# A change to a kernel

A Trainium2 kernel in Tile. Each change is traced through the code before it is run; then its result is given, and at the end why.

## The inputs

From the reference program:

~~~python
D_MODEL = 1024
BATCH = 1
SEQ = 256
DEPTH = 2
N_MIXERS = 2
N_CONV_LAYERS = (DEPTH + 1) // 2
N_ATTN_LAYERS = DEPTH // 2
N_HEADS = 16
HEAD_DIM = D_MODEL // N_HEADS
MOBA_BLOCK = 256
MOBA_TOP_K = 3
Q_CHUNK = 64
CONV_WIDTH = 31
D_FF = 4 * D_MODEL
N_MOD = 6
EPS = 1e-6
kernel_name = "hybrid_conv_moba_adaln_trunk"
_drawn_inputs = setup_inputs
def setup_inputs(seed: int = 0) -> dict:
    key = jax.random.key(seed)
    ks = iter(jax.random.split(key, 32))
    nrm = lambda shape, s: jax.random.normal(next(ks), shape, jnp.float32) * s
    D = D_MODEL
    return {
        "x": nrm((BATCH, SEQ, D), 1.0),
        "c": nrm((BATCH, D), 1.0),
        "ada_w": nrm((DEPTH, D, N_MOD * D), 0.5 * D ** -0.5),
        "ada_b": nrm((DEPTH, N_MOD * D), 0.02),
        "mix_norm_g": 1.0 + nrm((DEPTH, D), 0.1),
        "mlp_norm_g": 1.0 + nrm((DEPTH, D), 0.1),
        "conv_w_in": nrm((N_CONV_LAYERS, D, 2 * D), D ** -0.5),
        "conv_b_in": nrm((N_CONV_LAYERS, 2 * D), 0.02),
        "conv_dw": nrm((N_CONV_LAYERS, CONV_WIDTH, D), CONV_WIDTH ** -0.5),
        "conv_dw_b": nrm((N_CONV_LAYERS, D), 0.02),
        "conv_ln_g": 1.0 + nrm((N_CONV_LAYERS, D), 0.1),
        "conv_ln_b": nrm((N_CONV_LAYERS, D), 0.02),
        "conv_w_out": nrm((N_CONV_LAYERS, D, D), D ** -0.5),
        "conv_b_out": nrm((N_CONV_LAYERS, D), 0.02),
        "attn_w_qkv": nrm((N_ATTN_LAYERS, D, 3 * D), D ** -0.5),
        "attn_q_norm_g": 1.0 + nrm((N_ATTN_LAYERS, HEAD_DIM), 0.1),
        "attn_k_norm_g": 1.0 + nrm((N_ATTN_LAYERS, HEAD_DIM), 0.1),
        "attn_w_o": nrm((N_ATTN_LAYERS, D, D), D ** -0.5),
        "mlp_w1": nrm((DEPTH, D, D_FF), D ** -0.5),
        "mlp_w2": nrm((DEPTH, D_FF, D), D_FF ** -0.5),
    }
def setup_inputs(seed=0):
    import zlib
    import numpy as np
    out = dict(_drawn_inputs(seed))
    spreads = {}
    factors = {'conv_b_in': 8.0,
     'conv_dw_b': 7.632,
     'conv_ln_b': 8.0,
     'conv_b_out': 8.0,
     'attn_q_norm_g': 8.0,
     'attn_k_norm_g': 6.435}
    for name, (base, spread) in spreads.items():
        noise = np.random.default_rng([zlib.crc32(name.encode()), seed]).standard_normal(out[name].shape)
        drawn = base * np.exp(spread * noise) if base else spread * noise
        out[name] = __import__('jax').numpy.asarray(drawn.astype(out[name].dtype))
    for name, factor in factors.items():
        out[name] = (out[name] * factor).astype(out[name].dtype)
    return out
~~~

## The kernel

This version passes the check below. Parts that the changes do not touch are left out, as marked.

~~~python
from contextlib import ExitStack
import concourse.bass as bass
import concourse.tile as tile
from concourse import mybir
from concourse.masks import make_identity
from concourse._compat import with_exitstack
F32 = mybir.dt.float32
F32R = mybir.dt.float32r
I32 = mybir.dt.int32
AF = mybir.ActivationFunctionType
OP = mybir.AluOpType
AX = mybir.AxisListType
P = 128
S = 256
D = 1024
KT = D // P
FF = 4096
H = 16
DH = 64
TAPS = 31
EPS = 1e-6
NE = S + 2
PE_CONV = (2, 3, 4, 5, 6, 7)
DVE_CONV = (0, 1)
@with_exitstack
def trunk(ctx, tc, x, c, ada_w, ada_b, mix_g, mlp_g, w_in, b_in, dw, dw_b, ln_g, ln_b, w_out, b_out,
# ... lines 27 to 30 left out
    const = ctx.enter_context(tc.tile_pool(name="const", bufs=1))
    wp = ctx.enter_context(tc.tile_pool(name="wp", bufs=3))
    work = ctx.enter_context(tc.tile_pool(name="work", bufs=3))
    small = ctx.enter_context(tc.tile_pool(name="small", bufs=4))
    mmp = ctx.enter_context(tc.tile_pool(name="mmp", bufs=4, space=bass.MemoryType.PSUM))
    axp = ctx.enter_context(tc.tile_pool(name="axp", bufs=3, space=bass.MemoryType.PSUM))
    dram = ctx.enter_context(tc.tile_pool(name="dram", bufs=6, space=bass.MemoryType.DRAM))
    def aux(name):
        return axp.tile([P, 512], F32, name=name, tag="ax")
    def held(name):
        return axp.tile([P, 512], F32, name=name, tag="a1", bufs=1)
    def mm_bank(name):
        return mmp.tile([P, 512], F32, name=name, tag="mm")
    clock = [0]
    later = []
    behind = []
    def at(d, f):
        later.append((clock[0] + d, f))
    def tick():
        clock[0] += 1
        due = [x for x in later if x[0] <= clock[0]]
        later[:] = [x for x in later if x[0] > clock[0]]
        for _, f in sorted(due, key=lambda x: x[0]):
            f()
    def drain():
        while later:
            tick()
    def aside(n):
        for _ in range(min(n, len(behind))):
            behind.pop(0)()
    cctx = ExitStack()
    cp = cctx.enter_context(tc.tile_pool(name="conv", bufs=1))
    sp = cctx.enter_context(tc.tile_pool(name="start", bufs=1))
    kctx = ExitStack()
    kp_ = kctx.enter_context(tc.tile_pool(name="keep", bufs=4))
    ident = const.tile([P, P], F32, name="ident")
    make_identity(nc, ident)
    VEC, cols, box = {}, {}, {}
    def v128(ap):
        return ap.rearrange("l (n p) -> (l n) p", p=P)
    def stage(name, parts, eng):
        rows = sp.tile([P, P], F32, name=name + "r")
        at_ = 0
        for nm, ap, n in parts:
            if ap.shape[-1] == P:
                eng.dma_start(rows[at_:at_ + n, :], ap)
            else:
                for h in range(2):
                    eng.dma_start(rows[at_:at_ + 1, h * DH:(h + 1) * DH], ap)
            VEC[nm] = (name, at_)
            at_ += n
        return rows[:at_]
    def stage_t(name, rows):
        n = rows.shape[0]
        ps = aux("vt")
        pe.transpose(ps[:, :n], rows, ident[:n, :n])
        cols[name] = const.tile([P, n], F32, name=name)
        dve.tensor_copy(cols[name], ps[:, :n])
    def warm_up(n):
        ps = aux("wu")
        for _ in range(n):
            pe.matmul(ps[:, :P], ident, ident, start=True, stop=True)
    def V(name, i=0, n=1):
        t, at_ = VEC[name]
        return cols[t][:, at_ + i:at_ + i + n]
    rows_a = stage("va", [("c", v128(c), 8)], sy)
    xt = sp.tile([P, 2 * 1152], F32, name="xt", tag="xt")[:, :2 * D].rearrange("p (t d) -> p t d", t=2)
    sc0 = wp.tile([P, 2048], F32, name="raw", bufs=5)
    sy.dma_start(sc0, ada_w[0, :, D:D + 256].rearrange("(k p) n -> p k n", p=P))
    for t in range(2):
        sy.dma_start(xt[:, t], x[0, t * P:(t + 1) * P, :])
    warm = small.tile([P, 1], F32, name="warm")
    dve.memset(warm, 0.0)
    act.activation(warm, warm, AF.Sigmoid)
    rows_b = stage("vb", [("mix", v128(mix_g), 16), ("adab", v128(ada_b), 96)], act)
    cond = const.tile([P, KT, 32], F32, name="cond")
    dve.memset(cond, 0.0)
    stage_t("va", rows_a)
    csig = small.tile([P, KT], F32, name="csig")
    act.activation(csig, V("c", 0, KT), AF.Sigmoid)
    dve.tensor_mul(cond[:, :, 0], V("c", 0, KT), csig)
    warm_up(8)
    stage_t("vb", rows_b)
    warm_up(0)
    ones2 = const.tile([P, P], F32, name="ones2")
    pool.memset(ones2, 1.0 / S)
    ones1 = const.tile([P, 1], F32, name="ones1")
    pool.memset(ones1, 1.0)
    onesD = const.tile([P, 1], F32, name="onesD")
    pool.memset(onesD, 1.0 / D)
    hsel = const.tile([P, 32], F32, name="hsel")
# ... lines 122 to 124 left out
    xT = const.tile([P, KT, S], F32, name="xT")
    xh = const.tile([P, KT, NE], F32R, name="xh")
    xl = const.tile([P, KT, NE], F32R, name="xl")
    pool.memset(xh[:, :, S:].bitcast(F32), 0.0)
    pool.memset(xl[:, :, S:].bitcast(F32), 0.0)
    rs_ext = const.tile([P, NE], F32, name="rs_ext")
    pool.memset(rs_ext, 1.0)
    mod = const.tile([P, 2, 6, KT], F32, name="mod")
    gm = const.tile([P, 2, 2, KT], F32, name="gm")
    ones32 = const.tile([P, 32], F32, name="ones32")
    pool.memset(ones32, 1.0)
    sel4 = const.tile([P, 4], F32, name="sel4")
    sel = const.tile([P, 32], F32, name="sel")
    pool.tensor_copy(sel4, ident[:, 0:P:32])
    def rsqrt(v, n):
        y = small.tile([P, 16], F32, name="rsq_y", tag="rsq_y")[:, :n]
        t = small.tile([P, 16], F32, name="rsq_t", tag="rsq_t")[:, :n]
        i = small.tile([P, 16], I32, name="rsq_i", tag="rsq_i")[:, :n]
        dve.tensor_scalar(i, v.bitcast(I32), 1, None, op0=OP.logical_shift_right)
        dve.tensor_scalar(y.bitcast(I32), i, -1.0, float(0x5F3759DF), op0=OP.mult, op1=OP.add)
        for _ in range(3):
            dve.tensor_mul(t, y, y)
            dve.scalar_tensor_tensor(t, t, -0.5, v, op0=OP.mult, op1=OP.mult)
            dve.scalar_tensor_tensor(y, t, 1.5, y, op0=OP.add, op1=OP.mult)
        return y
    def raw():
        return wp.tile([P, 2048], F32, name="raw", bufs=5)
    def load(src, into=None):
        r = raw() if into is None else into
        box["load"] = sy.dma_start(r, src).ins
        return r
    def split(r, pool_kt=3, parts=1):
        wh = wp.tile([P, 2048], F32R, name="wh")
        wl = wp.tile([P, 2048], F32R, name="wl")
        n = 2048 // parts
        for a in range(0, 2048, n):
            act.copy(wh[:, a:a + n], r[:, a:a + n])
            m = a + n - 256 * pool_kt
            if m > a:
                dve.tensor_sub(wl[:, a:m], r[:, a:m], wh[:, a:m].bitcast(F32))
            if pool_kt:
                pool.tensor_tensor(wl[:, m:a + n], r[:, m:a + n], wh[:, m:a + n].bitcast(F32), op=OP.subtract)
        return wh, wl
    def kmajor(src):
        return src.rearrange("(k p) n -> p k n", p=P)
    def mm3(ps, wh, wl, ah, al, start, stop, **kw):
        pe.matmul(ps, wh, ah, start=start, stop=False, **kw)
        pe.matmul(ps, wh, al, start=False, stop=False, **kw)
        pe.matmul(ps, wl, ah, start=False, stop=stop, **kw)
        tick()
    def ada_store(l, v, i0, n, ps):
        m = mod[:, l, v, i0:i0 + n]
        b = V("adab", 48 * l + 8 * v + i0, n)
        if len(ps.shape) == 3:
            dve.tensor_add(m.rearrange("p (a b) -> p a b", a=ps.shape[1]), ps,
                           b.rearrange("p (a b) -> p a b", a=ps.shape[1]))
        else:
            dve.tensor_add(m, ps, b)
        if v in (1, 4):
            g = V("mix" if v == 1 else "mlp", 8 * l + i0, n)
            dve.scalar_tensor_tensor(gm[:, l, v // 4, i0:i0 + n], m, 1.0, g, op0=OP.add, op1=OP.mult)
    def ada_q(l, v, q, r):
        r = r.rearrange("p (k n) -> p k n", k=KT)
        ps = aux("ada")
        for k in range(KT):
            g = k % 4
            pe.matmul(ps[32 * g:32 * g + 32, 0:256], cond[:, k, :], r[:, k, :], start=(k < 4), stop=(k >= 4),
                      tile_position=(0, 32 * g), skip_group_check=True)
        rs = work.tile([P, 256], F32, name="ada_s", bufs=2)
        act.copy(rs, ps[:, :256])
        def fin():
            pc = aux("adac")
            for i in range(2):
                pe.matmul(pc[:, i:i + 1], rs[:, i * P:(i + 1) * P], ones1, start=True, stop=True)
            ada_store(l, v, 2 * q, 2, pc[:, :2])
        return fin
    def gemv4(ps, vec32, r, first, last):
        for g in range(4):
            pe.matmul(ps[32 * g:32 * g + 32, 0:256], vec32, r[:, 256 * g:256 * g + 256], start=first, stop=last,
                      tile_position=(0, 32 * g), skip_group_check=True)
    def gemv4_copy(ps):
        rs = work.tile([P, 256], F32, name="ada_s", bufs=2)
        act.copy(rs, ps[:, :256])
        return rs
    def gemv4_cols(rs):
        pc = aux("adac")
        for i in range(2):
            pe.matmul(pc[:, 4 * i:4 * i + 4], rs[:, i * P:(i + 1) * P], sel4, start=True, stop=True)
        return pc[:, :8].rearrange("p (i g) -> p g i", i=2)
    def colsum(vec, put, d=24):
        ps = aux("cs")
        for g in range(4):
            pe.matmul(ps[32 * g:32 * g + 32, 0:256], ones32, vec[:, 256 * g:256 * g + 256], start=True, stop=True,
                      tile_position=(0, 32 * g), skip_group_check=True)
        rs = gemv4_copy(ps)
        at(d, lambda: put(gemv4_cols(rs)))
    ada_ps = {}
    def ada_load(l, v, kp, into=None):
        return load(kmajor(ada_w[l, 2 * kp * P:(2 * kp + 2) * P, v * D:(v + 1) * D]), into)
    def ada_pe(l, v, kp, r, bank=held, js=(0, 1)):
        if kp == 0 and js[0] == 0:
            ada_ps[l, v] = bank("ada")
        for j in js:
            gemv4(ada_ps[l, v], cond[:, 2 * kp + j, :], r[:, 1024 * j:1024 * j + 1024],
                  kp == 0 and j == 0, kp == 3 and j == 1)
        if kp == 3 and js[-1] == 1:
            rs = gemv4_copy(ada_ps[l, v])
            return lambda: ada_store(l, v, 0, KT, gemv4_cols(rs))
    def ada_dve(l, v, kp, d=32, r=None):
        r = ada_load(l, v, kp) if r is None else r
        if kp == 0:
            ada_ps[l, v] = work.tile([P, D], F32, name="ada_a", bufs=2)
        for c0 in (0, 512):
            a = ada_ps[l, v][:, c0:c0 + 512]
            for j in range(2):
                k = 2 * kp + j
                w = r[:, 1024 * j + c0:1024 * j + c0 + 512]
                if k == 0:
                    dve.tensor_scalar(a, w, cond[:, k, 0:1], None, op0=OP.mult)
                else:
                    dve.scalar_tensor_tensor(a, w, cond[:, k, 0:1], a, op0=OP.mult, op1=OP.add)
        def fin():
            colsum(ada_ps[l, v], lambda ps: ada_store(l, v, 0, KT, ps))
        if kp == 3:
            at(d, fin)
    xg = cp.tile([P, 2 * 1152], F32, name="xg")
    xnT = xg[:, :KT * S].rearrange("p (k s) -> p k s", k=KT)
    dq = cp.tile([P, KT, 32], F32, name="dq")
    dwT = cp.tile([P, len(DVE_CONV), TAPS], F32, name="dwT")
    def start_x():
        ins = {}
        for t in range(2):
            for i in range(0, KT, 4):
                ps = aux("xtp")
                for j in range(4):
                    pe.transpose(ps[:, j * P:(j + 1) * P], xt[:, t, (i + j) * P:(i + j + 1) * P], ident)
                ins[i] = (act.copy if i else dve.tensor_copy)(xT[:, i:i + 4, t * P:(t + 1) * P],
                                                              ps.rearrange("p (a b) -> p a b", a=4))
        return ins[0].ins, ins[4].ins
    def token_factors():
        ssq = small.tile([P, 2], F32, name="ssq0")
        for t in range(2):
            act.activation(xg[:, t * D:(t + 1) * D], xt[:, t], AF.Square, accum_out=ssq[:, t:t + 1])
        v0 = small.tile([P, 2], F32, name="v0")
        dve.tensor_scalar(v0, ssq, 1.0 / D, EPS, op0=OP.mult, op1=OP.add)
        r0 = rsqrt(v0, 2)
        def spread():
            ps = aux("r0b")
            for t in range(2):
                pe.transpose(ps[:, t * P:(t + 1) * P], r0[:, t:t + 1].to_broadcast([P, P]), ident)
            dve.tensor_copy(r0x, ps[:, :S])
            for i in range(KT):
                dve.tensor_mul(xnT[:, i, :], xT[:, i, :], r0x)
        at(36, spread)
    def conv_loads():
        Dr = sp.tile([P, D], F32, name="Dr")
        pool.memset(Dr, 0.0)
        for j in range(4):
            sy.dma_start(Dr[32 * j:32 * j + (8 if j < 3 else 7), :], dw[0, j::4, :])
        dwr = sp.tile([TAPS, len(DVE_CONV), P], F32, name="dwr")
        pool.dma_start(dwr, dw[0].rearrange("t (i p) -> t i p", p=P)[:, :len(DVE_CONV), :])
        return Dr, dwr
    def conv_consts(Dr, dwr):
        T = work.tile([P, D], F32, name="Tq", tag="ada_a", bufs=2)
        dve.transpose(T, Dr)
        dve.tensor_copy(dq.rearrange("p a (g q) -> p (a g) q", g=4), T.rearrange("p (n q) -> p n q", q=32)[:, :, :8])
        ps = aux("dwp")
        for i in DVE_CONV:
            pe.transpose(ps[:, TAPS * i:TAPS * (i + 1)], dwr[:, i, :], ident[:TAPS, :TAPS])
        n = len(DVE_CONV)
        dve.tensor_copy(dwT.rearrange("p a b -> p (a b)"), ps[:, :n * TAPS])
    UT, last_sg = {}, []
    def glu(i, psa, psg, ba, bg):
        sg = cp.tile([P, S], F32, name="sg", bufs=3)
        act.activation(sg, psg, AF.Sigmoid, bias=bg)
        last_sg[:] = [sg]
        if i == 5:
            UT[i] = box["vp"].tile([P, 288], F32, name="u5")
        else:
            UT[i] = cp.tile([P, 288], F32, **({"name": "u", "bufs": 3} if i in PE_CONV else {"name": f"u{i}"}))
        pool.memset(UT[i][:, 0:TAPS - 1], 0.0)
        dve.scalar_tensor_tensor(UT[i][:, TAPS - 1:TAPS - 1 + S], psa, ba, sg, op0=OP.add, op1=OP.mult)
        if i in PE_CONV:
            pool.memset(UT[i][:, TAPS - 1 + S:], 0.0)
    GW = {}
    def conv_rep(i):
        n = PE_CONV.index(i)
        if n in (0, 4):
            box["G"] = sp.tile([P, 2 * 1152], F32, name="G2", tag="xt")
        G = (xg if n in (2, 3) else box["G"])[:, 1152 * (n % 2):1152 * (n % 2 + 1)].rearrange("p (g x) -> p g x", g=4)
        W = work.tile([P, D], F32, name="W", tag="ada_a", bufs=2).rearrange("p (g q m) -> p g q m", g=4, q=8)
        pool.tensor_tensor(W, dq[:, i].rearrange("p (g q) -> p g q", g=4)[:, :, :, None].to_broadcast([P, 4, 8, 32]),
                           sel[:, None, None, :].to_broadcast([P, 4, 8, 32]), op=OP.mult)
        for g in range(4):
            ps = aux("rep")
            for r in range(4):
                pe.matmul(ps[32 * r:32 * r + 32, :284], ident[:, 32 * g:32 * g + 32], UT[i][:, r:r + 284],
                          start=True, stop=True, tile_position=(0, 32 * r), skip_group_check=True)
            (act.copy if g % 2 else dve.tensor_copy)(G[:, g, :284], ps[:, :284])
        GW[i] = G, W
    def conv_mm(i, taps, centre=None):
        G, W = GW[i]
        ps = mm_bank("cv")
        for q in range(8):
            for g in range(4):
                pe.matmul(ps[32 * g:32 * g + 32, :S], W[:, g, q, :], G[:, g, 4 * q:4 * q + S],
                          start=(q == 0), stop=(q == 7), tile_position=(0, 32 * g))
        if centre is None:
            act.activation(vT[i], ps[:, :S], AF.Identity, bias=V("dw_b", i))
        else:
            dve.scalar_tensor_tensor(vT[i], ps[:, :S], V("dw_b", i), centre, op0=OP.add, op1=OP.subtract)
            about(i)
        aside(taps)
    def conv_tap(i, t):
        u, v = UT[i], vT[i]
        if t == 0:
            dve.tensor_scalar(v, u[:, 0:S], dwT[:, i, 0:1], V("dw_b", i), op0=OP.mult, op1=OP.add)
        else:
            dve.scalar_tensor_tensor(v, u[:, t:t + S], dwT[:, i, t:t + 1], v, op0=OP.mult, op1=OP.add)
    def load_q(v, q):
        return load(kmajor(ada_w[0, :, v * D + q * 256:v * D + (q + 1) * 256]))
    def load_in(kp, hf):
        r = kp_.tile([P, 2048], F32, name="keep") if hf == 0 else raw()
        for j in range(2):
            sy.dma_start(r[:, 1024 * j:1024 * j + 1024].rearrange("p (a n) -> p a n", a=2),
                         w_in[0, (2 * kp + j) * P:(2 * kp + j + 1) * P, :].rearrange("p (a n) -> p a n", a=2)
                         [:, :, 512 * hf:512 * hf + 512])
        return r
    r0x = sp.tile([P, S], F32, name="r0x")
    def put_h1(i):
        g = gm[:, 0, 0, i:i + 1]
        a = act.activation(xh[:, i, :S], xT[:, i, :], AF.Copy, scale=g)
        b = dve.scalar_tensor_tensor(xl[:, i, :S], xT[:, i, :], g, xh[:, i, :S].bitcast(F32), op0=OP.mult, op1=OP.subtract)
        return a.ins, b.ins
    def put_h2(i):
        h = sp.tile([P, S], F32, name="h", bufs=2)
        act.activation(h, xnT[:, i, :], AF.Identity, bias=mod[:, 0, 0, i:i + 1], scale=gm[:, 0, 0, i:i + 1])
        act.copy(xh[:, i, :S], h)
        dve.tensor_sub(xl[:, i, :S], h, xh[:, i, :S].bitcast(F32))
    def in_mm(kp, wh, wl, outs):
        ns = (0, 4, 1, 5, 2, 6, 3, 7)
        order = [(n, j) for n in ns for j in range(2)] if kp == 3 else [(n, j) for j in range(2) for n in ns]
        for m, (n, j) in enumerate(order):
            i = 2 * kp + j
            o = 1024 * j + n * P
            mm3(outs[n], wh[:, o:o + P], wl[:, o:o + P], xh[:, i, :S], xl[:, i, :S],
                start=(i == 0 and n % 2 == 0), stop=(i == KT - 1), skip_group_check=True)
            if m % 2 == 1:
                aside(1)
    banks = [mm_bank("ci") for _ in range(4)]
    half = [b[:, j * S:(j + 1) * S] for b in banks for j in range(2)]
    rq = {(1, 0): sc0}
    keep = [load_in(0, 0)]
    fin = ada_q(0, 1, 0, rq[1, 0])
    x_ins = start_x()
    fin()
    for i in range(2):
        x_last = put_h1(i)
    pool.tensor_tensor(sel, ident[:, 0:32], ident[:, 32:64], op=OP.add)
    pool.tensor_tensor(sel, sel, ident[:, 64:96], op=OP.add)
    pool.tensor_tensor(sel, sel, ident[:, 96:128], op=OP.add)
    def scale_h(q):
        fin = ada_q(0, 1, q, rq[1, q])
        def go():
            fin()
            for i in (2 * q, 2 * q + 1):
                put_h1(i)
        at(3, go)
    def share(q):
        if q == 0:
            box["sh"] = held("sh")
        for k in (2 * q, 2 * q + 1):
            gemv4(box["sh"], mod[:, 0, 0, k:k + 1].to_broadcast([P, 32]), keep[q][:, 1024 * (k % 2):1024 * (k % 2) + 1024],
                  k == 0, k == KT - 1)
    def shift_h(q):
        fin = ada_q(0, 0, q, rq[0, q])
        def go():
            fin()
            for i in (2 * q, 2 * q + 1):
                put_h2(i)
            at(6, lambda: share(q))
        at(3, go)
    lw = None
    for kp in range(4):
        if kp < 3:
            rq[1, kp + 1] = load_q(1, kp + 1)
            keep.append(load_in(kp + 1, 0))
        else:
            for q in range(3):
                rq[0, q] = load_q(0, q)
            r_h1 = load_in(0, 1)
            rq[0, 3] = load_q(0, 3)
        with tc.issue_after(x_ins[0]), tc.issue_after(x_ins[1]):
            wh, wl = split(keep[kp], 0 if kp < 2 else 3, 2 if kp < 2 else 1)
        if kp < 3:
            at(4, lambda: scale_h(kp + 1))
        else:
            at(4, lambda: shift_h(0))
            at(14, lambda: shift_h(1))
        in_mm(kp, wh, wl, half)
        if kp == 0:
            with tc.issue_after(x_last[0]), tc.issue_after(x_last[1]):
                token_factors()
            rows_c = stage("vc", [("b_in", v128(b_in), 16), ("dw_b", v128(dw_b), 8), ("ln_g", v128(ln_g), 8),
                                  ("ln_b", v128(ln_b), 8), ("b_out", v128(b_out), 8), ("mlp", v128(mlp_g), 16),
                                  ("qn", qn_g, 1), ("kn", kn_g, 1)], pool)
            lw = conv_loads()
    w_h1 = split(r_h1, 3, 2)
    ev = sp.tile([P, 2 * 1152], F32, name="ev", tag="xt")[:, :2 * D].rearrange("p (n s) -> p n s", n=8)
    for b in (0, 2, 1, 3):
        dve.tensor_tensor(ev[:, 2 * b:2 * b + 2, :], banks[b].rearrange("p (a s) -> p a s", a=2),
                          r0x[:, None, :].to_broadcast([P, 2, S]), op=OP.mult)
    banks = [mm_bank("ci") for _ in range(4)]
    half2 = [b[:, j * S:(j + 1) * S] for b in banks for j in range(2)]
    stage_t("vc", rows_c)
    bias0 = const.tile([P, 2, 4], F32, name="bias0")
    vT = {}
    ectx = ExitStack()
    r, r3, r_wo01 = {}, [], []
    def w_out_load(kp):
        return load(kmajor(w_out[0, 2 * kp * P:(2 * kp + 2) * P, :]))
    def early():
        return box["ep"].tile([P, 2048], F32, name="early")
    def shares(pc):
        for a in range(2):
            dve.tensor_add(bias0[:, a].rearrange("p (a b) -> p a b", a=2), pc[:, 2 * a:2 * a + 2],
                           V("b_in", 8 * a, 4).rearrange("p (a b) -> p a b", a=2))
        kctx.close()
        vp = box["vp"] = cctx.enter_context(tc.tile_pool(name="convw", bufs=1))
        vt = vp.tile([P, KT, S], F32, name="vT")
        for i in range(KT):
            vT[i] = vt[:, i, :]
        box["ep"] = ectx.enter_context(tc.tile_pool(name="early", bufs=2))
        r_wo01.extend(w_out_load(kp) for kp in range(2))
        r[2, 0] = ada_load(0, 2, 0)
        r3.append(ada_load(0, 3, 0, early()))
        for i in (0, 1, 2, 3):
            glu(i, ev[:, i, :], ev[:, 4 + i, :], bias0[:, 0, i:i + 1], bias0[:, 1, i:i + 1])
        behind.extend(lambda i=i, t=t: conv_tap(i, t) for i in DVE_CONV for t in range(TAPS))
    at(10, lambda: shift_h(2))
    at(20, lambda: shift_h(3))
    def shares_sum():
        rs = gemv4_copy(box["sh"])
        at(3, lambda: shares(gemv4_cols(rs)))
        at(22, lambda: conv_rep(2))
        at(27, lambda: conv_rep(3))
    at(31, shares_sum)
    for kp in range(4):
        wh, wl = w_h1
        if kp < 3:
            w_h1 = split(load_in(kp + 1, 1), 4, 2)
        in_mm(kp, wh, wl, half2)
        if kp == 0:
            conv_consts(*lw)
    for i in range(4, 8):
        glu(i, half2[i - 4], half2[i], V("b_in", i), V("b_in", 8 + i))
    act.activation(warm, last_sg[0][:, 0:1], AF.Silu)
    wo = [split(t, 5) for t in r_wo01]
    r[2, 1] = ada_load(0, 2, 1)
    fin = {}
    def ada0(v, kp, js=(0, 1)):
        fin[v] = ada_pe(0, v, kp, r[v, kp], js=js)
    vp = box["vp"]
    m0 = vp.tile([P, S], F32, name="m0")
    order = (2, 3, 0, 1, 4, 5, 6, 7)
    lnsq = {}
    def about(i):
        lnsq[i] = vp.tile([P, S], F32, name="sq", bufs=4)
        act.activation(lnsq[i], vT[i], AF.Square)
    def sums(n):
        for z, i in enumerate(order[n:n + 2]):
            for g, src in ((2 * z, vT[i]), (2 * z + 1, lnsq[i])):
                pe.matmul(vps[32 * g:32 * g + 32, :S], ones32, src, start=(n == 0), stop=(n == 6),
                          tile_position=(0, 32 * g), skip_group_check=True)
    for kp in (2, 3):
        r[2, kp] = ada_load(0, 2, kp)
    r3.append(ada_load(0, 3, 1, early()))
    conv_mm(2, 4)
    conv_rep(4)
    conv_mm(3, 4)
    conv_rep(5)
    mps = aux("mean")
    for n in range(2):
        pe.matmul(mps[:, :S], ones2, vT[order[n]], start=(n == 0), stop=(n == 1))
    act.copy(m0, mps[:, :S])
    for kp in range(4):
        r[4, kp] = ada_load(0, 4, kp)
    conv_mm(4, 8, m0)
    conv_rep(6)
    for i in (2, 3):
        dve.tensor_sub(vT[i], vT[i], m0)
        about(i)
    conv_mm(5, 12, m0)
    conv_rep(7)
    aside(100)
    for i in (0, 1):
        b = dve.tensor_sub(vT[i], vT[i], m0)
        about(i)
    with tc.issue_after(b.ins):
        for kp in range(2):
            ada_dve(0, 3, kp, r=r3[kp])
    conv_mm(6, 0, m0)
    for kp in range(3):
        ada0(2, kp)
    vps = mm_bank("var")
    sums(0)
    sums(4)
    conv_mm(7, 0, m0)
    sums(2)
    ada0(2, 3, (0,))
    sums(6)
    rs = gemv4_copy(vps)
    ada0(2, 3, (1,))
    pc = aux("lnc")
    for t in range(2):
        pe.matmul(pc[:, 4 * t:4 * t + 4], rs[:, t * P:(t + 1) * P], sel4, start=True, stop=True)
    ada0(4, 0)
    ada0(4, 1)
    pc = pc[:, :8].rearrange("p (t z m) -> p t z m", t=2, z=2)
    vv = small.tile([P, 2, 2], F32, name="vv")
    dve.tensor_copy(vv, pc[:, :, 0, :])
    dve.tensor_add(vv, vv, pc[:, :, 1, :])
    mean, var = small.tile([P, 2], F32, name="mean"), small.tile([P, 2], F32, name="lnv")
    dve.tensor_scalar(mean, vv[:, :, 0], 1.0 / D, None, op0=OP.mult)
    dve.tensor_scalar(var, vv[:, :, 1], 1.0 / D, EPS, op0=OP.mult, op1=OP.add)
    m2 = small.tile([P, 2], F32, name="m2")
    dve.tensor_mul(m2, mean, mean)
    dve.tensor_sub(var, var, m2)
    rl = rsqrt(var, 2)
    mps = aux("mps")
    for t in range(2):
        pe.transpose(mps[:, t * P:(t + 1) * P], mean[:, t:t + 1].to_broadcast([P, P]), ident)
    mb = vp.tile([P, S], F32, name="mb")
    act.copy(mb, mps[:, :S])
    ada0(4, 2)
    fin[2]()
    rps = aux("rps")
    for t in range(2):
        pe.transpose(rps[:, t * P:(t + 1) * P], rl[:, t:t + 1].to_broadcast([P, P]), ident)
    ada0(4, 3)
    at(2, fin[4])
    ectx.close()
    lp = cctx.enter_context(tc.tile_pool(name="lnout", bufs=1))
    yh = lp.tile([P, KT, S], F32R, name="yh")
    yl = lp.tile([P, KT, S], F32R, name="yl")
    ysplit = {}
    for i in range(KT):
        pool.tensor_tensor(vT[i], vT[i], mb, op=OP.subtract)
        dve.tensor_mul(vT[i], vT[i], rps[:, :S])
        y = vp.tile([P, S], F32, name="sq", bufs=4)
        act.activation(yh[:, i, :], vT[i], AF.Silu, bias=V("ln_b", i), scale=V("ln_g", i))
        act.activation(y, vT[i], AF.Silu, bias=V("ln_b", i), scale=V("ln_g", i))
        ysplit[i] = dve.tensor_sub(yl[:, i, :], y, yh[:, i, :].bitcast(F32))
    act.activation(warm, y[:, 0:1], AF.Exp)
    gqk = const.tile([P, 1], F32, name="gqk")
    dve.scalar_tensor_tensor(gqk, V("qn"), DH ** -0.5, V("kn"), op0=OP.mult, op1=OP.mult)
    def residual_bias():
        gb = small.tile([P, KT], F32, name="gb")
        dve.tensor_mul(gb, mod[:, 0, 2, :], V("b_out", 0, 8))
        for i in range(KT):
            dve.tensor_scalar(xT[:, i, :], xT[:, i, :], gb[:, i:i + 1], None, op0=OP.add)
    at(16, residual_bias)
    wo.append(split(w_out_load(2), 5))
    r3 += [ada_load(0, 3, kp) for kp in (2, 3)]
    for kp in (2, 3):
        with tc.issue_after(ysplit[2 * kp - 4].ins):
            ada_dve(0, 3, kp, 33, r=r3[kp])
    def norm_prep(l, m, i, acc):
        if i == 0:
            act.activation(acc, xT[:, i, :], AF.Square)
        else:
            q = work.tile([P, S], F32, name="nsq")
            act.activation(q, xT[:, i, :], AF.Square)
            (pool if i < 6 else dve).tensor_tensor(acc, acc, q, op=OP.add)
        g = gm[:, l, m, i:i + 1]
        act.activation(xh[:, i, :S], xT[:, i, :], AF.Copy, scale=g)
        dve.scalar_tensor_tensor(xl[:, i, :S], xT[:, i, :], g, xh[:, i, :S].bitcast(F32), op0=OP.mult, op1=OP.subtract)
    def norm_shift(l, v):
        sh = mod[:, l, v, :]
        act.copy(xh[:, :, S], sh)
        dve.tensor_sub(xl[:, :, S], sh, xh[:, :, S].bitcast(F32))
    def norm_scale(acc):
        box = []
        def sums():
            ps = aux("nss")
            for t in range(2):
                pe.matmul(ps[:, t:t + 1], acc[:, t * P:(t + 1) * P], onesD, start=True, stop=True)
            v = small.tile([P, 2], F32, name="nv")
            dve.tensor_scalar(v, ps[:, :2], EPS, None, op0=OP.add)
            box.append(rsqrt(v, 2))
        def spread():
            ps = aux("nrs")
            for t in range(2):
                pe.transpose(ps[:, t * P:(t + 1) * P], box[0][:, t:t + 1].to_broadcast([P, P]), ident)
            dve.tensor_copy(rs_ext[:, :S], ps[:, :S])
        at(17, sums)
        at(36, spread)
    def kouter(src, ah, al, gate, l, m, ready=()):
        banks = [mm_bank("ko") for _ in range(4)]
        o8 = [b[:, j * S:(j + 1) * S] for b in banks for j in range(2)]
        for kp in range(4):
            wh, wl = ready[kp] if kp < len(ready) else split(load(kmajor(src[2 * kp * P:(2 * kp + 2) * P, :])))
            if kp == 3:
                drain()
            nj = [(n, j) for j in range(2) for n in range(8)] if kp < 3 else [(n, j) for n in range(8) for j in range(2)]
            for n, j in nj:
                i = 2 * kp + j
                o = 1024 * j + n * P
                if i == 0:
                    pe.matmul(o8[n], wh[:, o:o + P], ah[:, i, :], start=(n % 2 == 0), stop=False, skip_group_check=True)
                    pe.matmul(o8[n], wl[:, o:o + P], ah[:, i, :], start=False, stop=False, skip_group_check=True)
                    continue
                if i == 1 and n == 0:
                    for q in range(8):
                        pe.matmul(o8[q], wh[:, q * P:(q + 1) * P], al[:, 0, :], start=False, stop=False,
                                  skip_group_check=True)
                        tick()
                mm3(o8[n], wh[:, o:o + P], wl[:, o:o + P], ah[:, i, :], al[:, i, :],
                    start=False, stop=(i == KT - 1), skip_group_check=True)
        acc = work.tile([P, S], F32, name="acc", bufs=2)
# ... lines 645 to 651 left out
    def evict(ps, t):
        dve.tensor_mul(t, ps[:, :NE], rs_ext)
    def six(splits, name, finish):
# ... lines 655 to 658 left out
        for k, f in kf:
            o = 256 * k + P * (f % 2)
            wh, wl = w[f // 2]
            mm3(ps[f][:, :NE], wh[:, o:o + P], wl[:, o:o + P], xh[:, k, :], xl[:, k, :],
                start=(k == 0), stop=(k == KT - 1))
        wh, wl = splits(2)
        for j in range(2):
            ps.append((held, aux)[j](name))
            for k in range(KT):
                o = 256 * k + P * j
                mm3(ps[4 + j][:, :NE], wh[:, o:o + P], wl[:, o:o + P], xh[:, k, :], xl[:, k, :],
                    start=(k == 0), stop=(k == KT - 1))
        for f in range(6):
            finish(ps[f], f)
    def mlp(l, slots):
        def fill():
            for f in slots.pop(0) if slots else ():
                f()
        with tc.tile_pool(name=f"mlp{l}", bufs=1) as mp:
            sh = mp.tile([P, FF // P, S], F32R, name="sh")
            sl = mp.tile([P, FF // P, S], F32R, name="sl")
            def finish(ps, f):
                t = mp.tile([P, NE], F32, name="tx", bufs=3)
                evict(ps, t)
                s = mp.tile([P, S], F32, name="s2", bufs=4)
                act.activation(s, t[:, :S], AF.Relu, bias=t[:, S:S + 1])
                act.activation(sh[:, f, :], s, AF.Square)
                act.activation(s, s, AF.Square)
                dve.tensor_sub(sl[:, f, :], s, sh[:, f, :].bitcast(F32))
            def w1_split(b):
                return split(load(kmajor(w1[l, :, b * 256:(b + 1) * 256])), (4 if b < 3 else 1) if l == 0 else (4 if b < 3 else 0), 2)
            six(w1_split, "m1", finish)
            for _ in range(3):
                fill()
            for b in range(3, FF // 256):
                wh, wl = w1_split(b)
                for j in range(2):
                    f = 2 * b + j
                    ps = mm_bank("m1")
                    for k in range(KT):
                        o = 256 * k + P * j
                        mm3(ps[:, :NE], wh[:, o:o + P], wl[:, o:o + P], xh[:, k, :], xl[:, k, :],
                            start=(k == 0), stop=(k == KT - 1))
                    finish(ps, f)
                fill()
            def put_out(n):
                po = aux("ot")
                for t in range(2):
                    pe.transpose(po[:, t * P:(t + 1) * P], xT[:, n, t * P:(t + 1) * P], ident)
                o = mp.tile([P, S], F32, name="ot", bufs=2)
                act.copy(o, po[:, :S])
                sy.dma_start(out[0, :, n * P:(n + 1) * P].rearrange("(t p) n -> p t n", p=P),
                             o.rearrange("p (t n) -> p t n", t=2))
            if l == 0:
                acc = work.tile([P, S], F32, name="acc", bufs=2)
            for b in range(D // 256):
                ps = [mm_bank("m2") for _ in range(2)]
                for kc in range(4):
                    wh, wl = split(load(kmajor(w2[l, kc * D:(kc + 1) * D, b * 256:(b + 1) * 256])), 1 if l == 0 else 0, 2)
                    for j in range(2):
                        for k in range(KT):
                            o = 256 * k + P * j
                            kk = kc * KT + k
                            mm3(ps[j][:, :S], wh[:, o:o + P], wl[:, o:o + P], sh[:, kk, :], sl[:, kk, :],
                                start=(kk == 0), stop=(kk == FF // P - 1))
                        if kc < 3:
# ... lines 725 to 730 left out
                        else:
                            at(12, lambda n=n: put_out(n))
                    fill()
            if l == 0:
# ... lines 735 to 739 left out
    slots = [[] for _ in range(32)]
    for half, vs in enumerate(seq):
        fs = [lambda l=l, v=v, q=q: ada_dve(l, v, q) for l, v in vs for q in range(4)]
        for n, f in enumerate(fs):
            slots[(1 if half == 0 else 15) + n * 15 // len(fs)].append(f)
    mlp(0, slots)
    with tc.tile_pool(name="attn", bufs=1) as ap:
        dist = ap.tile([P, 384], F32, name="dist")
# ... lines 748 to 753 left out
        slopes = ap.tile([P, H], F32, name="slopes")
        for h in range(H):
            pool.memset(slopes[:, h:h + 1], 2.0 ** (-8.0 * (h + 1) / H))
        oh = ap.tile([P, KT, S], F32R, name="oh")
        ol = ap.tile([P, KT, S], F32R, name="ol")
        qt = (slice(0, 128), slice(128, 384))
        class Heads:
            def __init__(self, b):
                self.b, self.tx, self.p, self.pT = b, {}, {}, {}
            def plan(self, t):
                ts = (2, 5, 11, 24, 26, (30, 40), (52, 70), (60, 78)) if self.b < 3 else (1, 11, 15, 27, 24, (31, 38), (47, 55), (55, 63))
                at(t + ts[0], self.squares)
                at(t + ts[1], self.stats)
                at(t + ts[2], self.norms)
                at(t + ts[3], self.keys)
                at(t + ts[4], self.values)
                for j in range(2):
                    at(t + ts[5][j], lambda j=j: self.scores(j))
                    at(t + ts[6][j], lambda j=j: self.turn(j))
                    at(t + ts[7][j], lambda j=j: self.product(j))
            def squares(self):
                tx = self.tx
                self.q = [ap.tile([P, S], F32, name="q", bufs=4) for _ in range(2)]
                self.k = [ap.tile([P, S], F32, name="k", bufs=4) for _ in range(2)]
                self.sq = {}
                for z, dst in ((0, self.q), (1, self.k)):
                    for j in range(2):
                        t = tx[z, j]
                        sq = self.sq[2 * z + j] = ap.tile([P, S], F32, name="asq", bufs=4)
                        act.activation(sq, t[:, :S], AF.Square, bias=t[:, S:S + 1])
                        dve.tensor_scalar(dst[j], t[:, :S], t[:, S:S + 1], None, op0=OP.add)
            def stats(self):
                st = aux("st")
                for g in range(4):
                    pe.matmul(st[32 * g:32 * g + 32, :S], hsel, self.sq[g], start=True, stop=True,
                              tile_position=(0, 32 * g), skip_group_check=True)
                self.sr = ap.tile([P, S], F32, name="sr", bufs=2)
                act.copy(self.sr, st[:, :S])
            def norms(self):
                st = aux("stt")
                for tt in range(2):
                    pe.transpose(st[:, tt * P:(tt + 1) * P], self.sr[:, tt * P:(tt + 1) * P], ident)
                vs = small.tile([P, 16], F32, name="vs")
                dve.tensor_scalar(vs.rearrange("p (g t h) -> p t g h", g=4, t=2),
                                  st[:, :S].rearrange("p (t g h) -> p t g h", t=2, g=4)[:, :, :, 0:2], EPS, None,
                                  op0=OP.add)
                self.r = rsqrt(vs, 16)
                self.rb = ap.tile([P, 8, DH], F32, name="rb", bufs=2)
                dve.tensor_copy(self.rb, self.r[:, 8:16, None].to_broadcast([P, 8, DH]))
            def values(self):
                pvt = aux("pvt")
                for j in range(2):
                    t = self.tx[2, j]
                    v = ap.tile([P, S], F32, name="v", bufs=4)
                    act.activation(v, t[:, :S], AF.Identity, bias=t[:, S:S + 1])
                    for tt in range(2):
                        pe.transpose(pvt[:, (2 * j + tt) * P:(2 * j + tt + 1) * P], v[:, tt * P:(tt + 1) * P], ident)
                self.vt = ap.tile([P, 4, P], F32, name="vt", bufs=2)
                act.copy(self.vt.rearrange("p a b -> p (a b)"), pvt)
            def keys(self):
                kb = aux("kb")
                for n in range(4):
                    pe.transpose(kb[:, n * P:(n + 1) * P], self.rb[:, 2 * n:2 * n + 2, :].rearrange("p a b -> p (a b)"),
                                 ident)
                for j in range(2):
                    dve.scalar_tensor_tensor(self.k[j], self.k[j], gqk, kb[:, j * S:(j + 1) * S],
                                             op0=OP.mult, op1=OP.mult)
            def scores(self, j):
                hd = 4 * self.b + 2 * j
                bias = ap.tile([P, 2, 384], F32, name="bias", bufs=2)
# ... lines 824 to 830 left out
                p = self.p[j] = ap.tile([P, 2, 384], F32, name="p", bufs=2)
                mx = small.tile([P, 4], F32, name="mx")
                sm = small.tile([P, 4], F32, name="sm")
# ... lines 834 to 850 left out
            def turn(self, j):
                self.pT[j] = ap.tile([P, 2, 384], F32, name="pT", bufs=2)
                for h in range(2):
                    pt = aux("pt")
                    for n in range(3):
                        pe.transpose(pt[:, n * P:(n + 1) * P], self.p[j][:, h, n * P:(n + 1) * P], ident)
                    act.copy(self.pT[j][:, h], pt[:, :384])
            def product(self, j):
                ps = aux("po")[:, :S]
                for n in range(2):
                    for h in range(2):
                        hs = slice(h * DH, (h + 1) * DH)
                        pT = self.pT[j][:, h, 0:256] if n == 0 else self.pT[j][:, h, 256:384]
                        pe.matmul(ps[hs, n * P:], self.vt[:, 2 * j + n, hs], pT, start=(n == 0),
                                  stop=(n == 1), skip_group_check=True)
                i = 2 * self.b + j
                act.copy(oh[:, i, :], ps)
                dve.tensor_sub(ol[:, i, :], ps, oh[:, i, :].bitcast(F32))
        for b in range(4):
            hb = Heads(b)
            def take(ps, n):
                t = hb.tx[n // 2, n % 2] = ap.tile([P, NE], F32, name="tqkv", bufs=8)
                evict(ps, t)
            def qkv_split(z):
                return split(load(kmajor(w_qkv[0, :, z * D + b * 256:z * D + (b + 1) * 256])), 5)
            if b == 0:
                six(qkv_split, "qkv", take)
                hb.plan(0)
            for z in range(3 if b == 0 else 0, 3):
                wh, wl = qkv_split(z)
                if z == 2:
                    hb.plan(7 if b < 3 else 0)
                for j in range(2):
                    ps = mm_bank("qkv")
                    for k in range(KT):
                        o = 256 * k + P * j
                        mm3(ps[:, :NE], wh[:, o:o + P], wl[:, o:o + P], xh[:, k, :], xl[:, k, :],
                            start=(k == 0), stop=(k == KT - 1))
                    take(ps, 2 * z + j)
        kouter(w_o[0], oh, ol, mod[:, 1, 2, :], 1, 1)
    mlp(1, [[]] * 9 + [[lambda q=q: ada_dve(1, 5, q)] for q in range(4)])
_INS = ["x", "c", "ada_w", "ada_b", "mix_norm_g", "mlp_norm_g", "conv_w_in", "conv_b_in", "conv_dw", "conv_dw_b",
        "conv_ln_g", "conv_ln_b", "conv_w_out", "conv_b_out", "attn_w_qkv", "attn_q_norm_g", "attn_k_norm_g",
        "attn_w_o", "mlp_w1", "mlp_w2"]
_OUTS = [((1, 256, 1024), "float32")]
def kernel(**inputs):
# ... lines 897 to 901 left out
    for name in _INS:
        a = np.ascontiguousarray(inputs[name])
        arrays[f"in_{name}_dram"] = a
        args.append(nc.dram_tensor(f"in_{name}_dram", a.shape, mybir.dt.from_np(a.dtype), kind="ExternalInput").ap())
    for i, (shape, dtype) in enumerate(_OUTS):
        args.append(nc.dram_tensor(f"out_{i}_dram", shape, mybir.dt.from_np(np.dtype(dtype)), kind="ExternalOutput").ap())
    with tile.TileContext(nc) as tc:
        trunk(tc, *args)
    r = run_bass_kernel_spmd(nc, [arrays], core_ids=[0])
    return r.results[0]["out_0_dram"]
~~~

## The check

Each version is built for the chip and then run in the instruction-level simulator with its race detector on. The run must end, and the outputs must be finite and agree with the reference within bounds. A version can fail by a data race, a semaphore race, a deadlock, NaN or inf, wrong values, a read of memory that it has not written, or a refusal by the build. The simulator fills memory that was never written with NaN and refuses most reads of bytes that still belong to an earlier tile. Tile gives a tile its slot at its first write; tiles of one tag take their slots in the order in which the code first writes them, while other ready work may be reordered; a deadlock over slots is found when the kernel is built. The race detector takes semaphore waits and drains, with what follows from them, as order. Queue order serves between TensorE's matmuls and transposes, except in the row-tile case below; on another engine it does not order a compute instruction's write after an earlier compute instruction's read, whatever the distance. It also counts as data races, when nothing orders them, two engines on one PSUM bank and 32-partition quadrant, reads included; two matmuls from different row tiles of one tiling mode into one bank and quadrant; and two Pool instructions in which different Q7 cores both read or both write the same 16 partitions, the cores being counted from each operand's start partition. A wait on an engine's compute instruction covers its earlier compute instructions. Most reads of SBUF or PSUM bytes last written under another tensor's name are refused, padding included.

## Change 1, to the kernel above

~~~diff
--- before.py
+++ after.py
@@ -306,24 +306,26 @@
         dve.scalar_tensor_tensor(UT[i][:, TAPS - 1:TAPS - 1 + S], psa, ba, sg, op0=OP.add, op1=OP.mult)
         if i in PE_CONV:
             pool.memset(UT[i][:, TAPS - 1 + S:], 0.0)
-    GW = {}
-    def conv_rep(i):
-        n = PE_CONV.index(i)
-        if n in (0, 4):
-            box["G"] = sp.tile([P, 2 * 1152], F32, name="G2", tag="xt")
-        G = (xg if n in (2, 3) else box["G"])[:, 1152 * (n % 2):1152 * (n % 2 + 1)].rearrange("p (g x) -> p g x", g=4)
+    GW, GS = {}, {}
+    def conv_weights(i):
         W = work.tile([P, D], F32, name="W", tag="ada_a", bufs=2).rearrange("p (g q m) -> p g q m", g=4, q=8)
         pool.tensor_tensor(W, dq[:, i].rearrange("p (g q) -> p g q", g=4)[:, :, :, None].to_broadcast([P, 4, 8, 32]),
                            sel[:, None, None, :].to_broadcast([P, 4, 8, 32]), op=OP.mult)
-        for g in range(4):
+        GW[i] = W
+    def conv_rep(i, g0):
+        n = PE_CONV.index(i)
+        if n in (0, 4) and g0 == 0:
+            box["G"] = sp.tile([P, 2 * 1152], F32, name="G2", tag="xt")
+        G = (xg if n in (2, 3) else box["G"])[:, 1152 * (n % 2):1152 * (n % 2 + 1)].rearrange("p (g x) -> p g x", g=4)
+        for g in (g0, g0 + 1):
             ps = aux("rep")
             for r in range(4):
                 pe.matmul(ps[32 * r:32 * r + 32, :284], ident[:, 32 * g:32 * g + 32], UT[i][:, r:r + 284],
                           start=True, stop=True, tile_position=(0, 32 * r), skip_group_check=True)
             (act.copy if g % 2 else dve.tensor_copy)(G[:, g, :284], ps[:, :284])
-        GW[i] = G, W
+        GS[i] = G
     def conv_mm(i, taps, centre=None):
-        G, W = GW[i]
+        G, W = GS[i], GW[i]
         ps = mm_bank("cv")
         for q in range(8):
             for g in range(4):
@@ -378,6 +380,7 @@
     fin = ada_q(0, 1, 0, rq[1, 0])
     x_ins = start_x()
     fin()
+    warm_up(6)
     for i in range(2):
         x_last = put_h1(i)
     pool.tensor_tensor(sel, ident[:, 0:32], ident[:, 32:64], op=OP.add)
@@ -402,9 +405,11 @@
             fin()
             for i in (2 * q, 2 * q + 1):
                 put_h2(i)
-            at(6, lambda: share(q))
+            at(3, lambda: share(q))
         at(3, go)
     lw = None
+    with tc.issue_after(x_ins[0]), tc.issue_after(x_ins[1]):
+        w_h1 = {0: split(keep[0], 0, 2)}
     for kp in range(4):
         if kp < 3:
             rq[1, kp + 1] = load_q(1, kp + 1)
@@ -414,17 +419,18 @@
                 rq[0, q] = load_q(0, q)
             r_h1 = load_in(0, 1)
             rq[0, 3] = load_q(0, 3)
-        with tc.issue_after(x_ins[0]), tc.issue_after(x_ins[1]):
-            wh, wl = split(keep[kp], 0 if kp < 2 else 3, 2 if kp < 2 else 1)
-        if kp < 3:
-            at(4, lambda: scale_h(kp + 1))
-        else:
-            at(4, lambda: shift_h(0))
-            at(14, lambda: shift_h(1))
-        in_mm(kp, wh, wl, half)
+        wh, wl = w_h1[kp]
         if kp == 0:
             with tc.issue_after(x_last[0]), tc.issue_after(x_last[1]):
                 token_factors()
+        if kp < 3:
+            w_h1[kp + 1] = split(keep[kp + 1], 0 if kp == 0 else 3, 2 if kp == 0 else 1)
+            at(4, lambda: scale_h(kp + 1))
+        else:
+            for q in range(4):
+                at(2 + 4 * q, lambda q=q: shift_h(q))
+        in_mm(kp, wh, wl, half)
+        if kp == 0:
             rows_c = stage("vc", [("b_in", v128(b_in), 16), ("dw_b", v128(dw_b), 8), ("ln_g", v128(ln_g), 8),
                                   ("ln_b", v128(ln_b), 8), ("b_out", v128(b_out), 8), ("mlp", v128(mlp_g), 16),
                                   ("qn", qn_g, 1), ("kn", kn_g, 1)], pool)
@@ -440,7 +446,7 @@
     bias0 = const.tile([P, 2, 4], F32, name="bias0")
     vT = {}
     ectx = ExitStack()
-    r, r3, r_wo01 = {}, [], []
+    r, r_wo01 = {}, []
     def w_out_load(kp):
         return load(kmajor(w_out[0, 2 * kp * P:(2 * kp + 2) * P, :]))
     def early():
@@ -457,18 +463,20 @@
         box["ep"] = ectx.enter_context(tc.tile_pool(name="early", bufs=2))
         r_wo01.extend(w_out_load(kp) for kp in range(2))
         r[2, 0] = ada_load(0, 2, 0)
-        r3.append(ada_load(0, 3, 0, early()))
+        r[2, 1] = ada_load(0, 2, 1)
+        for kp in range(2):
+            r[3, kp] = ada_load(0, 3, kp, early())
         for i in (0, 1, 2, 3):
             glu(i, ev[:, i, :], ev[:, 4 + i, :], bias0[:, 0, i:i + 1], bias0[:, 1, i:i + 1])
         behind.extend(lambda i=i, t=t: conv_tap(i, t) for i in DVE_CONV for t in range(TAPS))
-    at(10, lambda: shift_h(2))
-    at(20, lambda: shift_h(3))
     def shares_sum():
         rs = gemv4_copy(box["sh"])
         at(3, lambda: shares(gemv4_cols(rs)))
-        at(22, lambda: conv_rep(2))
-        at(27, lambda: conv_rep(3))
-    at(31, shares_sum)
+        for i in (2, 3):
+            conv_weights(i)
+            for h in range(2):
+                at(8 * i + 4 * h, lambda i=i, h=h: conv_rep(i, 2 * h))
+    at(7, shares_sum)
     for kp in range(4):
         wh, wl = w_h1
         if kp < 3:
@@ -480,7 +488,6 @@
         glu(i, half2[i - 4], half2[i], V("b_in", i), V("b_in", 8 + i))
     act.activation(warm, last_sg[0][:, 0:1], AF.Silu)
     wo = [split(t, 5) for t in r_wo01]
-    r[2, 1] = ada_load(0, 2, 1)
     fin = {}
     def ada0(v, kp, js=(0, 1)):
         fin[v] = ada_pe(0, v, kp, r[v, kp], js=js)
@@ -498,48 +505,56 @@
                           tile_position=(0, 32 * g), skip_group_check=True)
     for kp in (2, 3):
         r[2, kp] = ada_load(0, 2, kp)
-    r3.append(ada_load(0, 3, 1, early()))
+    for kp in range(4):
+        r[4, kp] = ada_load(0, 4, kp)
+    for kp in (2, 3):
+        r[3, kp] = ada_load(0, 3, kp)
     conv_mm(2, 4)
-    conv_rep(4)
     conv_mm(3, 4)
-    conv_rep(5)
+    conv_weights(4)
+    conv_rep(4, 0)
+    conv_rep(4, 2)
+    ada0(2, 0)
+    ada0(2, 1)
+    conv_weights(5)
+    conv_rep(5, 0)
+    conv_rep(5, 2)
     mps = aux("mean")
     for n in range(2):
         pe.matmul(mps[:, :S], ones2, vT[order[n]], start=(n == 0), stop=(n == 1))
     act.copy(m0, mps[:, :S])
-    for kp in range(4):
-        r[4, kp] = ada_load(0, 4, kp)
-    conv_mm(4, 8, m0)
-    conv_rep(6)
+    conv_mm(4, 6, m0)
+    conv_weights(6)
+    conv_rep(6, 0)
+    conv_rep(6, 2)
     for i in (2, 3):
         dve.tensor_sub(vT[i], vT[i], m0)
         about(i)
-    conv_mm(5, 12, m0)
-    conv_rep(7)
+    ada0(2, 2)
+    ada0(2, 3)
+    conv_mm(5, 8, m0)
+    conv_weights(7)
+    conv_rep(7, 0)
+    conv_rep(7, 2)
     aside(100)
     for i in (0, 1):
-        b = dve.tensor_sub(vT[i], vT[i], m0)
+        dve.tensor_sub(vT[i], vT[i], m0)
         about(i)
-    with tc.issue_after(b.ins):
-        for kp in range(2):
-            ada_dve(0, 3, kp, r=r3[kp])
     conv_mm(6, 0, m0)
-    for kp in range(3):
-        ada0(2, kp)
     vps = mm_bank("var")
     sums(0)
     sums(4)
     conv_mm(7, 0, m0)
     sums(2)
-    ada0(2, 3, (0,))
+    ada0(4, 0)
     sums(6)
     rs = gemv4_copy(vps)
-    ada0(2, 3, (1,))
+    ada0(4, 1)
     pc = aux("lnc")
     for t in range(2):
         pe.matmul(pc[:, 4 * t:4 * t + 4], rs[:, t * P:(t + 1) * P], sel4, start=True, stop=True)
-    ada0(4, 0)
-    ada0(4, 1)
+    ada0(4, 2)
+    ada0(4, 3)
     pc = pc[:, :8].rearrange("p (t z m) -> p t z m", t=2, z=2)
     vv = small.tile([P, 2, 2], F32, name="vv")
     dve.tensor_copy(vv, pc[:, :, 0, :])
@@ -556,13 +571,15 @@
         pe.transpose(mps[:, t * P:(t + 1) * P], mean[:, t:t + 1].to_broadcast([P, P]), ident)
     mb = vp.tile([P, S], F32, name="mb")
     act.copy(mb, mps[:, :S])
-    ada0(4, 2)
+    ada0(3, 0)
     fin[2]()
     rps = aux("rps")
     for t in range(2):
         pe.transpose(rps[:, t * P:(t + 1) * P], rl[:, t:t + 1].to_broadcast([P, P]), ident)
-    ada0(4, 3)
+    for kp in (1, 2, 3):
+        ada0(3, kp)
     at(2, fin[4])
+    at(6, fin[3])
     ectx.close()
     lp = cctx.enter_context(tc.tile_pool(name="lnout", bufs=1))
     yh = lp.tile([P, KT, S], F32R, name="yh")
@@ -585,10 +602,6 @@
             dve.tensor_scalar(xT[:, i, :], xT[:, i, :], gb[:, i:i + 1], None, op0=OP.add)
     at(16, residual_bias)
     wo.append(split(w_out_load(2), 5))
-    r3 += [ada_load(0, 3, kp) for kp in (2, 3)]
-    for kp in (2, 3):
-        with tc.issue_after(ysplit[2 * kp - 4].ins):
-            ada_dve(0, 3, kp, 33, r=r3[kp])
     def norm_prep(l, m, i, acc):
         if i == 0:
             act.activation(acc, xT[:, i, :], AF.Square)
~~~

### Trace

1. The hunks, in order.
- `conv_rep` is split into `conv_weights(i)` (Pool, reads `dq`, `sel`, writes a `W` tile of tag `ada_a`, bufs=2) and `conv_rep(i, g0)` (two groups per call, tags `ax`, `xt`, tile `xg`).
- `conv_mm` takes `G, W = GS[i], GW[i]`.
- `warm_up(6)` is added: one `ax` bank, six matmuls.
- `share(q)` is delayed 3 ticks instead of 6; `split(keep[0])` is hoisted before the loop.
- First loop: splits run one trip ahead (tags `wh`, `wl`, bufs=3); `token_factors` moves before `in_mm(0)`; all four `shift_h(q)` fire at `2 + 4 * q`.
- `r3` is removed.
- `shares` loads `r[2,1]` (tag `raw`, bufs=5) and two `early` tiles; `shares_sum` moves from `at(31)` to `at(7)` and calls `conv_weights`.
- The old `r[2,1]` load is removed.
- Eight `raw` loads are hoisted; the conv and `ada0` calls are reordered; `ada_dve(0,3,·)` is dropped.
- `ada0(3,·)` on TensorE (tags `a1`, `ada_s`); `at(6, fin[3])`.
- The last `ada_dve(0,3,·)` block is removed.

2. The clock. `mm3` ends in `tick()`, and `in_mm` issues 16 `mm3` per call. The first loop covers ticks 1–16, 17–32, 33–48, 49–64. The second loop covers 65–80, 81–96, 97–112, 113–128. In the second loop's trip kp=0, index m ticks at 65+m.

3. First loop, splits and `token_factors`. `w_h1[0]`, `[1]`, `[2]` take the three `wh` slots. `w_h1[3]` is traced at clock 32 and needs the slot of `w_h1[0]`, whose last reader is tick 16. `token_factors` now runs at clock 0, so `at(36, spread)` fires at 36. Is `xnT` written before `put_h2` reads it? The first `put_h2` is at 48+2+3 = 53, after 36. `r0x` is read by `ev` after 64. Both reads have their writer.

4. `shift_h(q)` fires at 50, 54, 58, 62; `go` at 53, 57, 61, 65; `share(q)` at 56, 60, 64, 68. Does `put_h2` overwrite `xh` too early? At 53 it writes columns i=0,1 (last read at 16); at 61, i=4,5 (last read at 48); at 65, i=6,7 (last read at 64). The second loop reads i=6,7 from tick 113. `share(3)` carries `k == KT - 1` at 68, and `shares_sum` at 64+7 = 71 copies `box["sh"]` after it. At clock 48 the `raw` tiles are `rq[0,0..2]`, `r_h1`, `rq[0,3]`: five for five slots, `rq[1,3]` having been read at 36. Nothing waits in a cycle.

5. `warm_up(6)` writes `ps[:, :P]` of a fresh `ax` tile from `ident`, with `start=True, stop=True`; its operands are SBUF in, PSUM out, and no later reader exists.

6. Who writes `dq` before `conv_weights`? `shares_sum` fires at tick 71 (kp=0, m=6) and there runs `for i in (2, 3): conv_weights(i)` directly, not through `at`. Each call is `pool.tensor_tensor(W, dq[:, i].rearrange(...)...)`, reading `dq[:, 2]` and `dq[:, 3]`, 32 fp32 values per partition each. The only writer of `dq` is `dve.tensor_copy(dq.rearrange("p a (g q) -> p (a g) q", g=4), T...)` in `conv_consts`. That is called by `if kp == 0: conv_consts(*lw)` after `in_mm(0, ...)` returns, at clock 80. In the passing code the first read was in `conv_rep(2)` at 64+31+22 = 117, after 80. Now 71 precedes 80: both Pool instructions are traced ahead of the first write of `dq`. No read-after-write edge can reach them; the later copy is ordered after them as a write after a read. They read bytes never written under the name `dq`, on every schedule.

7. The same question for `dwT`. `shares` fires at 71+3 = 74 (m=9) and ends with `behind.extend(... conv_tap(i, t) ...)`. Back in `in_mm`, `if m % 2 == 1: aside(1)` holds for m=9, so `conv_tap(0, 0)` is traced at once and reads `dwT[:, 0, 0:1]`. m=11, 13, 15 trace taps 1, 2, 3. The writer `dve.tensor_copy(dwT.rearrange(...), ps[:, :n * TAPS])` is in `conv_consts`, at 80. In the passing code `shares` ran at 98. Four more reads precede their writer.

8. Tag `ada_a`, two slots. First writes are now W2 (71), W3 (71), `Tq` (80), W4, W5, W6, W7. `dve.transpose(T, Dr)` needs the slot of W2, released by `conv_mm(2, 4)` after tick 128. Does `conv_mm(2)` need anything behind `Tq`? It reads W2 and `GS[2]`; `GS[2]` comes from `UT[2]` through `conv_rep(2,0)` at 71+16 = 87 and `conv_rep(2,2)` at 91. None has a data edge from `Tq`. The chain W2, `conv_mm(2)`, `Tq`, `dq` write then runs in that order, with other ready VectorE work moving ahead of the transpose. It closes into a cycle only if the read of `dq` is held until `dq` owns a slot; the Trainium skill does not say how the builder treats such a read. Either way the root is the early read of step 6.

9. `G2` on tag `xt`. It is created at 87 (`n in (0, 4) and g0 == 0`); `ev`, the earlier holder, is last read by `glu(0..3)` at 74. `conv_rep(3,·)` at 95 and 99 fills the second half, columns 1152–2303. The second `G2`, in `conv_rep(6,0)`, follows `conv_mm(2)` and `conv_mm(3)`. `conv_mm` reads up to column 4·7+256 = 284, which the copies `G[:, g, :284]` cover for all four g across the two calls.

10. `raw` later on. At 74 `r_wo01` (two), `r[2,0]`, `r[2,1]` hold four slots. `load_in(2,1)` and `load_in(3,1)` pass through the fifth, each freed by its `split`. After `wo` is split, `r[2,0..3]` and `r[4,0]` fill five; `r[4,1..3]` and `r[3,2..3]` wait on `ada0(2,0)`, `(2,1)`, `(2,2)`, `(2,3)`, `(4,0)` in turn, each of which precedes the waiting tile's own reader.

11. Tags `a1` and `ada_s`. The held bank passes from `sh` to v=2, v=4, v=3, each released by its `gemv4_copy` at `kp == 3`. `ada_s` (bufs=2): v=2's copy stays until `fin[2]()`; the `vps` copy is freed by the `lnc` matmuls before `ada0(4,3)` writes; `ada0(3,3)` writes after `fin[2]()`. `ectx.close()` follows `ada0(3,1)`, the last reader of an `early` tile. `fin[3]` is pending at 6 ticks and `kouter` has `drain()` at kp=3; the call of `norm_shift` that reads `mod[:,0,3]` is in lines left out.

12. Weighing. The slot rotations of steps 3, 4, 9, 10, 11 close. Certain on every schedule: `conv_weights(2)` and `(3)` at tick 71 read `dq`, and four `conv_tap` calls from tick 74 read `dwT`, ahead of `conv_consts` at tick 80. The slot cycle of step 8 is possible only under builder behaviour that the printed lines do not show, so it ranks below. The version is expected to fail first on the read of unwritten `dq`.

Verdict before the run: it reads memory that it has not written, or goes out of bounds (chance of passing: 2 in 100).

### Result

The version read memory that it had not written, or went out of bounds.

~~~text
RuntimeError: Attempt to read data for sbuf tensor dq_152 (id: 30) accessed memory that's uninitialized
~~~

## Trying a fix

Step 6 found this fault: `dq_152` is the `dq` tile that `conv_weights(2)` reads from tick 71. Step 7 adds `dwT`, from tick 74. A repair must trace `conv_consts` ahead of both; placing it before the second loop serves both and restores `Tq` before the first `W`.

~~~diff
--- before.py
+++ after.py
@@ -444,4 +444,5 @@
     half2 = [b[:, j * S:(j + 1) * S] for b in banks for j in range(2)]
     stage_t("vc", rows_c)
+    conv_consts(*lw)
     bias0 = const.tile([P, 2, 4], F32, name="bias0")
     vT = {}
@@ -483,6 +484,4 @@
             w_h1 = split(load_in(kp + 1, 1), 4, 2)
         in_mm(kp, wh, wl, half2)
-        if kp == 0:
-            conv_consts(*lw)
     for i in range(4, 8):
         glu(i, half2[i - 4], half2[i], V("b_in", i), V("b_in", 8 + i))
~~~

`lw` is set in the first loop's trip 0, so both constants can be written at clock 64. `Tq` then takes a slot of `ada_a` first, and its slot is freed by the copy into `dq`, which also removes the possible cycle of step 8. `dwp` needs one short-lived `ax` slot. What remains is a fault that the unwritten read hid, in the left-out lines or in the reordered `raw`, `a1` and `ada_s` rotations, which close in the printed code. Chance of passing: 86 in 100.

The patched version passed the check.

The pass confirms that the fault was the trace order: `conv_consts` now stands ahead of the reads of `dq`, and the same move covers `dwT`, whose early reads no run showed alone. The patched version was not run on a chip. The patch cures the fault and keeps the change's schedule; the transposes and copies of `conv_consts` are now traced ahead of `in_mm(0, ...)`. By the printed order the head of `shares_sum` would serve too (not run).

## Why change 1 failed

The code fixes the trace order, and Tile takes dependencies from each tile's access history in that order, so a read traced before its only writer does not wait for it. The delay in `at(31, shares_sum)`, and the further delay before `conv_rep(2)`, had kept these reads behind `conv_consts`.

A chip would be harmed too (not run): `W` for channel tiles 2 and 3 (128 channels each) would be built from stale SBUF bytes and fed to `conv_mm`.

The trace in hindsight. The forecast was right, and step 6 decided it; its ticks recount correctly. Step 1 miscounts when it says that eight `raw` loads are hoisted: eight stand together, but `r[2,2]` and `r[2,3]` are unchanged lines, so six moved there (`r[4,0..3]`, `r[3,2..3]`). Nothing in the verdict rests on that count. The result settles step 8's doubt: the build found no `ada_a` cycle, since the run got as far as reading data. Step 7's early reads are not shown by any run, the message stopping at the first tile; the patched version lacks them. Its pass agrees, in the simulator, with the rotations closed in steps 3, 4, 9, 10 and 11. In step 11 the release at `kp == 3` holds for v=2, v=4 and v=3 only; `sh` is released by the `gemv4_copy` in `shares_sum`, and the verdict does not rest on it. Step 11 left the reader of `mod[:,0,3]` to left-out lines.

To carry over. When a change shortens an `at(d, f)` delay or moves a read into an earlier callback, compute the tick at which the callback is traced and compare it with the tick at which the write that each of its reads needs is traced, including the reads of work it queues on `behind`.
